# A change to a kernel

A Trainium2 kernel in Tile. Each change is traced through the code before it is run; then its result is given, and at the end why.

## The inputs

From the reference program:

~~~python
D_MODEL = 1024
BATCH = 1
SEQ = 1024
DEPTH = 1
GM_WIDTH = D_MODEL
GM_GROUPS = 8
GM_GROUP_DIM = GM_WIDTH // GM_GROUPS
GM_CHUNK = 128
SSM_D_INNER = 2 * D_MODEL
SSM_HEAD_DIM = 64
SSM_HEADS = SSM_D_INNER // SSM_HEAD_DIM
SSM_GROUPS = 8
SSM_HEADS_PER_GROUP = SSM_HEADS // SSM_GROUPS
SSM_STATE = 128
SSM_CONV = 4
SSM_CHUNK = 128
SSM_CONV_DIM = SSM_D_INNER + 2 * SSM_GROUPS * SSM_STATE
N_BRANCH = 2
SPLITS = (
    GM_WIDTH,
    2 * GM_WIDTH,
    3 * GM_WIDTH,
    3 * GM_WIDTH + SSM_D_INNER,
    3 * GM_WIDTH + SSM_D_INNER + SSM_CONV_DIM,
    3 * GM_WIDTH + SSM_D_INNER + SSM_CONV_DIM + SSM_HEADS,
    3 * GM_WIDTH + SSM_D_INNER + SSM_CONV_DIM + SSM_HEADS + D_MODEL,
)
N_IN = 3 * GM_WIDTH + SSM_D_INNER + SSM_CONV_DIM + SSM_HEADS + N_BRANCH * D_MODEL
EPS = 1e-6
kernel_name = "hybrid_gmlp_ssd_gated_merge"
_drawn_inputs = setup_inputs
def setup_inputs(seed: int = 0) -> dict:
    key = jax.random.key(seed)
    ks = jax.random.split(key, 24)
    nrm = jax.random.normal
    L, D = DEPTH, D_MODEL
    dt0 = jnp.exp(jax.random.uniform(ks[10], (L, SSM_HEADS), minval=np.log(1e-3), maxval=np.log(1e-1)))
    return {
        "x": nrm(ks[0], (BATCH, SEQ, D), jnp.float32),
        "c": nrm(ks[1], (BATCH, D), jnp.float32),
        "ada_w": nrm(ks[2], (L, D, 3 * D), jnp.float32) * D ** -0.5,
        "ada_b": 0.01 * nrm(ks[3], (L, 3 * D), jnp.float32),
        "norm_w": 1.0 + 0.1 * nrm(ks[4], (L, D), jnp.float32),
        "w_in": nrm(ks[5], (L, D, N_IN), jnp.float32) * D ** -0.5,
        "gm_ln_w": 1.0 + 0.1 * nrm(ks[6], (L, GM_WIDTH), jnp.float32),
        "gm_ln_b": 0.01 * nrm(ks[7], (L, GM_WIDTH), jnp.float32),
        "gm_ws": nrm(ks[8], (L, GM_GROUPS, GM_CHUNK, GM_CHUNK), jnp.float32) * GM_CHUNK ** -0.5,
        "gm_bs": 1.0 + 0.1 * nrm(ks[9], (L, GM_GROUPS, GM_CHUNK), jnp.float32),
        "conv_w": nrm(ks[11], (L, SSM_CONV, SSM_CONV_DIM), jnp.float32) * SSM_CONV ** -0.5,
        "conv_b": 0.01 * nrm(ks[12], (L, SSM_CONV_DIM), jnp.float32),
        "dt_bias": dt0 + jnp.log(-jnp.expm1(-dt0)),
        "a_log": jnp.log(jax.random.uniform(ks[13], (L, SSM_HEADS), minval=1.0, maxval=16.0)),
        "d_skip": 1.0 + 0.1 * nrm(ks[14], (L, SSM_HEADS), jnp.float32),
        "ssm_norm_w": 1.0 + 0.1 * nrm(ks[15], (L, SSM_D_INNER), jnp.float32),
        "w_proj_a": nrm(ks[16], (L, GM_WIDTH, D), jnp.float32) * GM_WIDTH ** -0.5,
        "w_proj_b": nrm(ks[17], (L, SSM_D_INNER, D), jnp.float32) * SSM_D_INNER ** -0.5,
        "w_out": nrm(ks[18], (L, D, D), jnp.float32) * D ** -0.5,
        "final_norm_w": 1.0 + 0.1 * nrm(ks[19], (D,), jnp.float32),
    }
def setup_inputs(seed=0):
    import zlib
    import numpy as np
    out = dict(_drawn_inputs(seed))
    spreads = {}
    factors = {'ada_b': 5.493,
     'gm_ln_w': 3.422,
     'gm_ln_b': 39.527,
     'conv_b': 24.003,
     'd_skip': 20.294,
     'gm_bs': 2.72}
    for name, (base, spread) in spreads.items():
        noise = np.random.default_rng([zlib.crc32(name.encode()), seed]).standard_normal(out[name].shape)
        drawn = base * np.exp(spread * noise) if base else spread * noise
        out[name] = __import__('jax').numpy.asarray(drawn.astype(out[name].dtype))
    for name, factor in factors.items():
        out[name] = (out[name] * factor).astype(out[name].dtype)
    return out
~~~

## The kernel

This version passes the check below. Parts that the changes do not touch are left out, as marked.

~~~python
from contextlib import ExitStack, nullcontext
import concourse.bass as bass
import concourse.tile as tile
from concourse import mybir
from concourse._compat import with_exitstack
from concourse.masks import make_identity
F32 = mybir.dt.float32
F32R = mybir.dt.float32r
I32 = mybir.dt.int32
AF = mybir.ActivationFunctionType
ALU = mybir.AluOpType
PSUM = bass.MemoryType.PSUM
DRAM = bass.MemoryType.DRAM
P = 128
D = 1024
S = 1024
KT = D // P
NCH = S // P
NG = 8
HPG = 4
NH = 32
HD = 64
EPS = 1e-6
COL_U, COL_V, COL_ZG = 0, 1024, 2048
COL_Z = 3072
COL_XBC = 5120
COL_DT = 9216
COL_GA, COL_GB = 9248, 10272
@with_exitstack
def hybrid_kernel(
    ctx: ExitStack,
    tc: tile.TileContext,
    x, c, ada_w, ada_b, norm_w, w_in, gm_ln_w, gm_ln_b, gm_ws, gm_bs, conv_w, conv_b,
    dt_bias, a_log, d_skip, ssm_norm_w, w_proj_a, w_proj_b, w_out, final_norm_w,
    out,
):
    nc = tc.nc
    V, A, G, PE = nc.vector, nc.scalar, nc.gpsimd, nc.tensor
    ctx.enter_context(nc.allow_non_contiguous_dma(reason="small parameter vectors"))
    x, out = x[0], out[0]
# ... lines 41 to 47 stand in the diff
    gate_d = dram.tile([1, D], F32, name="gate_d", tag="gate_d")
    th_d = dram.tile([2 * D, S], F32, name="th_d", tag="th_d")
    const = ctx.enter_context(tc.tile_pool(name="const", bufs=1))
    wtp = ctx.enter_context(tc.tile_pool(name="wtp", bufs=2))
    psum = ctx.enter_context(tc.tile_pool(name="psum", bufs=2, space=PSUM))
    def pj_tile(name):
        return psum.tile([P, 1024], F32, name=name, tag="pj", bufs=2)
    def tr_tile(name):
        return psum.tile([P, 512], F32, name=name, tag="tr", bufs=1)
    def cs_tile(name):
        return psum.tile([P, 512], F32, name=name, tag="cs", bufs=1)
    def y_tile(name):
        return psum.tile([P, 512], F32, name=name, tag="y", bufs=2)
    def cst(shape, name, dt=F32):
        return const.tile(shape, dt, name=name, tag=name)
    ident = cst([P, P], "ident")
    make_identity(nc, ident)
    ones = cst([P, P], "ones")
    G.memset(ones, 1.0)
# ... lines 67 to 74 stand in the diff
        for _ in range(3):
            V.tensor_mul(tmp, dst, dst)
            V.scalar_tensor_tensor(tmp, tmp, -0.5, v, op0=ALU.mult, op1=ALU.mult)
            V.scalar_tensor_tensor(dst, tmp, 1.5, dst, op0=ALU.add, op1=ALU.mult)
    def mm3(acc, l, r, first, last):
        (lh, ll), (rh, rl) = l, r
        PE.matmul(acc, lh, rh, start=first, stop=False)
        PE.matmul(acc, lh, rl, start=False, stop=False)
        PE.matmul(acc, ll, rh, start=False, stop=last)
    def f32(t):
        return t.bitcast(F32)
    def load(dst, src, pin=False):
        ins = nc.sync.dma_start(dst, src)
        if pin:
            tc.keep_in_program_order(ins)
    def load_w(src, k0, nk, col, name, pin=False):
        raw = wtp.tile([P, 1024], F32, name=f"r_{name}", tag="wraw", bufs=2)
        hi = wtp.tile([P, 1024], F32R, name=f"h_{name}", tag="whi", bufs=3)
        lo = wtp.tile([P, 1024], F32R, name=f"l_{name}", tag="wlo", bufs=3)
        v = [t[:, : nk * P].rearrange("p (k c) -> p k c", k=nk) for t in (raw, hi, lo)]
        load(v[0], src[k0 * P : (k0 + nk) * P, col : col + P].rearrange("(k p) c -> p k c", p=P), pin)
        A.copy(v[1], v[0])
        G.tensor_sub(v[2], v[0], f32(v[1]))
        return v[1], v[2]
    par = cst([P, P], "par")
    par2 = cst([P, P], "par2")
    cwt = cst([P, P], "cwt")
# ... lines 102 to 108 stand in the diff
    snw = par2[:, 32:48]
    lnw = par2[:, 48:56]
# ... lines 111 to 117 stand in the diff
    for k in range(KT):
        for hs_, nm in ((hhi, "hhi"), (hlo, "hlo")):
            hs_.append([hp.tile([P, 512], F32R, name=f"{nm}{k}_{h}", tag=f"{nm}{k}_{h}") for h in range(2)])
    with tc.tile_pool(name="p0", bufs=1, reuse_waits="tile") as p0:
        xt = [p0.tile([P, D], F32, name=f"x{t}", tag=f"x{t}") for t in range(NCH)]
# ... lines 123 to 125 left out
        for src, n in [(c, 8), (norm_w, 8), (ada_b, 24)]:
            load(pk[0][at : at + n, :], src[0].rearrange("(r q) -> r q", q=P), pin=True)
# ... lines 128 to 132 left out
        for k in range(KT):
# ... lines 134 to 142 left out
            for tag, dt, b in (("wraw", F32, 2), ("whi", F32R, 3), ("wlo", F32R, 3)):
                w = wtp.tile([P, 1024], dt, name=f"{tag}0_{k}", tag=tag, bufs=b)
                v.append(w[:, : NW * P])
            raw, hi, lo = v
            load(raw, w_in[k * P : (k + 1) * P, COL_GA : COL_GA + NW * P], pin=True)
            A.copy(hi, raw)
            G.tensor_sub(lo, raw, f32(hi))
            wk.append((hi, lo))
            if k == 0:
                load_x(range(4, NCH))
        V.memset(pkb[:, 0], 0.0)
        at = 0
        for src, n in [(conv_b, 32), (ssm_norm_w, 16), (gm_ln_w, 8), (gm_ln_b, 8)]:
            load(pkb[at : at + n, 0], src[0].rearrange("(r q) -> r q", q=P), pin=True)
            at += n
# ... lines 158 to 164 stand in the diff
        V.tensor_scalar_add(par[:, 24:32], par[:, 24:32], 1.0)
        A.activation(sc, par[:, 0:8], AF.Tanh, scale=0.5)
        V.scalar_tensor_tensor(sc, sc, 1.0, par[:, 0:8], op0=ALU.add, op1=ALU.mult)
        V.tensor_scalar_mul(sc, sc, 0.5)
        def chain(k):
            acc = p0.tile([P, 2, P], F32, name=f"acc{k}", tag="acc", bufs=3)
            if k:
                t = p0.tile([P, 2, P], F32, name=f"acct{k}", tag="acct", bufs=2)
                for i in range(NP):
                    o = t if i else acc
                    G.tensor_mul(o, aw[k][:, i], sc[:, i : i + 1].unsqueeze(2).to_broadcast([P, 2, P]))
                    if i:
                        G.tensor_add(acc, acc, t)
# ... lines 178 to 184 left out
        ssq = p0.tile([P, NCH], F32, name="ssq", tag="ssq")
# ... lines 186 to 196 left out
        accs = []
        for i in range(2):
            pt = pj_tile(f"p_f{i}")
# ... lines 200 to 212 left out
        def transposes(k):
            for h in range(2):
                px = tr_tile(f"px{k}_{h}")
# ... lines 216 to 223 left out
        def rows_of_h(k):
            md = mds[k]
            for h in range(2):
                xT, hh, hl = xTs[k, h], hhi[k][h], hlo[k][h]
# ... lines 228 to 230 left out
        def first_products(k):
            wh, wl = wk[k]
            for h in range(2):
                hh, hl = hhi[k][h], hlo[k][h]
                for i in range(NW):
                    for lw, r in ((wh, hh), (wl, hh), (wh, hl)):
                        PE.matmul(accs[i][h], lw[:, i * P : (i + 1) * P], r,
                                  start=(k == 0 and lw is wh and r is hh), stop=(k == KT - 1 and r is hl))
# ... lines 239 to 241 left out
        for k in range(KT):
            if k + 1 < KT:
                with tc.high_priority():
                    transposes(k + 1)
                    modulation(k + 1)
# ... lines 247 to 258 stand in the diff
            rh, rl = rows(k)
            for lw, r in ((wh, rh), (wh, rl), (wl, rh)):
                for h in range(2):
# ... lines 262 to 268 stand in the diff
            if k % 2:
                yield
    def tblock(src, col, name, rows, k0=0, nk=KT, pin=False, last=False):
        got = []
        for _ in tblock_units(src, col, name, rows, k0, nk, got.append, pin, last):
            pass
        return got[0]
    def hrows(k):
        return hhi[k], hlo[k]
    with tc.tile_pool(name="p1", bufs=1, reuse_waits="tile") as p1:
        def n4(name, dt=F32):
            return p1.tile([P, 1024], dt, name=name, tag="n4", bufs=10)
        def raw4(name):
            return p1.tile([P, 1024], F32, name=name, tag="nraw", bufs=2)
        def vz(name):
            return p1.tile([P, 1024], F32, name=name, tag="vz", bufs=8)
        def small(name, tag=None):
            return p1.tile([P, NCH * NH], F32, name=name, tag=tag or name)
        def nblock(parts, name, pin=False):
            w = sum(n for _, n in parts)
# ... lines 289 to 295 stand in the diff
                for col, n in parts:
                    load(
# ... lines 298 to 309 stand in the diff
            for k in range(KT):
                for j in range(2):
                    t = 2 * tp + j
                    ts_ = slice(t % 4 * P, (t % 4 + 1) * P)
                    mm3(ps[:, j * 512 : j * 512 + w],
# ... lines 315 to 344 stand in the diff
            V.tensor_copy((par2, cwt)[i], pp[:, i * P : (i + 1) * P])
        V.tensor_scalar_mul(snw, snw, 0.5)
        def dt_factors():
            n = NCH * NH
            e, q, pl = sp_e, sp_q, sp_p
            V.scalar_tensor_tensor(e, dtr, -1.0, dtr, op0=ALU.mult, op1=ALU.max)
            A.activation(e, e, AF.Exp, scale=-1.0)
            V.tensor_scalar_add(q, e, 2.0)
            V.reciprocal(q, q)
            V.tensor_mul(e, e, q)
            V.tensor_mul(q, e, e)
            V.tensor_scalar_mul(pl, q, 1.0 / 19)
            for m in (17, 15, 13, 11, 9, 7, 5, 3):
                V.scalar_tensor_tensor(pl, pl, 1.0 / m, q, op0=ALU.add, op1=ALU.mult)
            V.scalar_tensor_tensor(pl, pl, 1.0, e, op0=ALU.add, op1=ALU.mult)
            V.tensor_scalar(dtr, dtr, 0.0, 0.5, op0=ALU.max, op1=ALU.mult)
            V.tensor_add(dth, dtr, pl)
            A.activation(abc, abc, AF.Exp)
            V.tensor_scalar_mul(abc, abc, -2.0)
            V.tensor_mul(adt.rearrange("p (a b) -> p a b", a=NCH), dth.rearrange("p (a b) -> p a b", a=NCH),
                         abc.unsqueeze(1).to_broadcast([P, NCH, NH]))
# ... lines 366 to 389 stand in the diff
            for q in range(2):
                pw = tr_tile(f"pw{q}")
                for i in range(4):
                    PE.transpose(pw[:, i * P : (i + 1) * P], wsn[:, q * 4 + i, :], ident)
                V.tensor_copy(wst[:, q * 4 : q * 4 + 4, :], pw.rearrange("p (a b) -> p a b", a=4))
            for q in range(2):
                pr = cs_tile(f"prs{q}")
                PE.matmul(pr, ones, wst[:, q * 4 : q * 4 + 4, :].rearrange("p a b -> p (a b)"), start=True, stop=True)
                for i in range(4):
                    g = q * 4 + i
                    gs = slice(g * P, (g + 1) * P)
                    V.scalar_tensor_tensor(bsb[:, gs], pr[:, i * P : (i + 1) * P], lnb[:, g : g + 1], bsb[:, gs],
# ... lines 402 to 415 stand in the diff
                    ns = slice(n * 512, (n + 1) * 512)
                    PE.matmul(pg, ones, gacc[:, ns], start=True, stop=True)
# ... lines 418 to 434 stand in the diff
        for b in range(2):
# ... lines 436 to 441 stand in the diff
                    V.bn_stats(bst[:, t, b, :], vs)
                    if b:
                        V.bn_aggr(mv[:, t, :], bst[:, t])
                if b:
                    vv = p1.tile([P, 3, 2], F32, name=f"vv{tp}", tag="vv", bufs=2)
                    V.tensor_scalar_add(vv[:, 0, :], mv[:, 2 * tp : 2 * tp + 2, 1], EPS)
                    rsqrt(vv[:, 1, :], vv[:, 0, :], vv[:, 2, :])
                    for t in (2 * tp, 2 * tp + 1):
                        V.tensor_scalar(vn[t], vn[t], mv[:, t, 0:1], vv[:, 1, t % 2 : t % 2 + 1],
                                        op0=ALU.subtract, op1=ALU.mult)
        def mix(g, ug):
            ya = n4(f"ya{g}")
            gs = slice(g * P, (g + 1) * P)
# ... lines 455 to 465 left out
        for g in range(NG):
            ps = tblock(w_in, COL_U + g * P, f"u{g}", hrows, pin=True)
            ug = n4(f"ug{g}")
            A.activation(ug, ps, AF.Gelu_apprx_tanh)
            ps = tblock(w_in, COL_ZG + g * P, f"zg{g}", hrows, pin=True)
            tz = n4(f"tz{g}")
            A.activation(tz, ps, AF.Tanh, scale=0.5)
            V.scalar_tensor_tensor(tz, tz, 1.0, ps, op0=ALU.add, op1=ALU.mult)
            V.scalar_tensor_tensor(ug, tz, 0.5, ug, op0=ALU.mult, op1=ALU.mult)
            ugs.append(ug)
            if g:
                mix(g - 1, ugs[g - 1])
        mix(NG - 1, ugs[NG - 1])
    with tc.tile_pool(name="p2y", bufs=2, reuse_waits="tile") as p2y, \
# ... lines 480 to 486 stand in the diff
                                           op0=ALU.mult, op1=ALU.add)
                th = p2y.tile([P, S], F32, name=f"th_{name}", tag="th", bufs=2)
# ... lines 489 to 511 stand in the diff
            def prep(self, s):
                g, t = self.g, self.t
                nm = f"{g}_{s}"
                dcy = p2.tile([P, HPG, 2, P], F32, name=f"dcy{nm}", tag="dcy")
# ... lines 516 to 601 stand in the diff
                    else:
# ... lines 603 to 628 stand in the diff
        def fillers():
            gi = NW
            for g in range(NG):
                if g < NG - 1:
                    for _ in groups[g + 1].blocks():
                        yield g
                for _ in range(gates[g]):
                    for _ in gate_block(gi):
                        yield g
                    gi += 1
        fill = fillers()
        drawn = [0] * NG
        def draw(g, n):
            while drawn[g] < n:
                w = next(fill, None)
                if w is None:
                    return
                drawn[w] += 1
        for _ in groups[0].blocks():
# ... lines 648 to 666 stand in the diff
                with tc.high_priority():
                    groups[g].post(1)
            draw(g, units)
    hpool.__exit__(None, None, None)
    with tc.tile_pool(name="p4", bufs=1, reuse_waits="tile") as p4:
        def mtile(name, dt=F32):
            return p4.tile([P, S], dt, name=name, tag="m", bufs=17)
        def y8(name, odd):
            return p4.tile([P, S], F32R, name=name, tag="y9" if odd else "y8", bufs=8)
        passes = [(ya_d, w_proj_a, 0, q * 4) for q in range(2)]
        passes += [(yb_d, w_proj_b, 8, q * 4) for q in range(4)]
# ... lines 678 to 683 stand in the diff
            return p4.tile([P, S], F32, name=f"tg{pn}_{dd}", tag="tg", bufs=3)
# ... lines 685 to 700 stand in the diff
                wl = y8(f"wol{k}", k >= 4)
                A.copy(wh, wr)
                V.tensor_sub(wl, wr, f32(wh))
                wo.append((wh, wl))
# ... lines 705 to 707 left out
        ths.append(tg_tile(0, 0))
        for pn, (src, wsrc, th0, k0) in enumerate(passes):
            yhl = nxt
            for dd in range(KT):
                th = ths.pop() if ths else tg_tile(pn, dd)
                ps = tblock(wsrc, dd * P, f"m{pn}_{dd}", lambda k: halves(yhl[k]), k0, 4, pin=pn > 0 or dd > 2,
                            last=pn == 0 and 0 < dd < 3)
# ... lines 715 to 746 left out
        def out_product(ps, t, k, cs, ordered=False):
# ... lines 748 to 764 left out
            sq = p4.tile([P, 4], F32, name=f"sq{t}", tag="sq", bufs=2)
# ... lines 766 to 797 left out
def kernel(**inputs):
# ... lines 799 to 805 left out
    for name in _INS:
        a = _np.ascontiguousarray(inputs[name])
        arrays[f"in_{name}_dram"] = a
        args.append(nc.dram_tensor(f"in_{name}_dram", a.shape, _mybir.dt.from_np(a.dtype), kind="ExternalInput").ap())
    for i, (shape, dtype) in enumerate(_OUTS):
        dt = _mybir.dt.from_np(_np.dtype(dtype))
        args.append(nc.dram_tensor(f"out_{i}_dram", shape, dt, kind="ExternalOutput").ap())
# ... lines 813 to 817 left out
~~~

## The check

Each version is built for the chip and then run in the instruction-level simulator with its race detector on. The run must end, and the outputs must be finite and agree with the reference within bounds. A version can fail by a data race, a semaphore race, a deadlock, NaN or inf, wrong values, a read of memory that it has not written, or a refusal by the build. The simulator fills memory that was never written with NaN and refuses most reads of bytes that still belong to an earlier tile. Tile gives a tile its slot at its first write; tiles of one tag take their slots in the order in which the code first writes them, while other ready work may be reordered; a deadlock over slots is found when the kernel is built.

## Change 1, to the kernel above

~~~diff
--- before.py
+++ after.py
@@ -41,7 +41,8 @@
     ada_w, w_in, gm_ws, gm_bs = ada_w[0], w_in[0], gm_ws[0], gm_bs[0]
     w_proj_a, w_proj_b, w_out = w_proj_a[0], w_proj_b[0], w_out[0]
     dram = ctx.enter_context(tc.tile_pool(name="dram", bufs=1, space=DRAM))
-    sz_d = dram.tile([S, 2048], F32, name="sz_d", tag="sz_d")
+    ea_d = dram.tile([NH, S], F32, name="ea_d", tag="ea_d")
+    rs_d = dram.tile([NG, S], F32, name="rs_d", tag="rs_d")
     acs_d = dram.tile([NH, S], F32, name="acs_d", tag="acs_d")
     ya_d = dram.tile([D, S], F32, name="ya_d", tag="ya_d")
     yb_d = dram.tile([2 * D, S], F32, name="yb_d", tag="yb_d")
@@ -67,8 +68,8 @@
     tri = cst([P, P], "tri")
     G.affine_select(out=tri, in_=ones, compare_op=ALU.is_ge, fill=0.0, base=0,
                     pattern=[[1, P]], channel_multiplier=-1)
-    cmask = cst([P, P], "cmask")
-    G.tensor_scalar_mul(cmask, tri, 0.25)
+    nhalf = cst([P, NCH], "nhalf")
+    V.memset(nhalf, -0.5)
     def rsqrt(dst, v, tmp):
         V.tensor_scalar(dst.bitcast(I32), v.bitcast(I32), -0.5, float(0x5F3759DF),
                         op0=ALU.mult, op1=ALU.add)
@@ -102,7 +103,7 @@
     pkb = cst([P, 2, P], "pkb")
     dtb = cst([P, NH], "dtb")
     abc = cst([P, NH], "abc")
-    dsk = cst([P, NH], "dsk")
+    dskt = cst([P, 16], "dskt")
     sc = cst([P, KT], "sc")
     conv_wt = cwt.rearrange("p (k i) -> p k i", k=4)
     conv_bt = par2[:, 0:32]
@@ -111,7 +112,6 @@
     lnb = par2[:, 56:64]
     NW = 3
     NP = 2
-    NB = 1
     hpool = tc.tile_pool(name="hpool", bufs=1)
     hp = hpool.__enter__()
     hhi, hlo = [], []
@@ -158,7 +158,9 @@
         load(pkb[:, 1], conv_w[0].rearrange("k (i q) -> (k i) q", q=P), pin=True)
         load(dtb, dt_bias.to_broadcast([P, NH]), pin=True)
         load(abc, a_log.to_broadcast([P, NH]), pin=True)
-        load(dsk, d_skip.to_broadcast([P, NH]), pin=True)
+        for hh in range(2):
+            load(dskt[hh * HD : (hh + 1) * HD, :],
+                 d_skip.rearrange("o (i h) -> h o i", h=2)[hh].to_broadcast([HD, 16]), pin=True)
         pp = tr_tile("pp")
         PE.transpose(pp[:, 0:P], pk[0], ident)
         V.tensor_copy(par, pp[:, 0:P])
@@ -247,12 +249,13 @@
                     rows_of_h(k + 1)
             first_products(k)
     dth = cst([P, NCH * NH], "dth")
+    dthq = cst([P, NCH * NH], "dthq")
     dde = cst([P, NCH * NH], "dde")
-    ea4 = cst([P, NCH * NH], "ea4")
-    acs = cst([P, NCH * NH], "acs")
+    nacs = cst([P, NCH * NH], "nacs")
     cd = cst([P, NCH * NH], "cd")
-    V.tensor_scalar_mul(dsk, dsk, 0.5)
-    def tblock_units(src, col, name, rows, k0, nk, done, pin=False, last=False):
+    ssq = cst([P, NG * NCH], "ssq")
+    V.tensor_scalar_mul(dskt, dskt, 0.5)
+    def tblock_units(src, col, name, rows, k0, nk, done, pin=False, last=False, order=False):
         wh, wl = load_w(src, k0, nk, col, name, pin)
         ps = pj_tile(f"p_{name}")
         for k in range(nk):
@@ -262,7 +265,7 @@
                     first = k == 0 and lw is wh and r is rh
                     ins = PE.matmul(ps[:, h * 512 : (h + 1) * 512], lw[:, k, :], r[h],
                                     start=first, stop=(k == nk - 1 and lw is wl))
-                    if last and first:
+                    if order or (last and first):
                         tc.keep_in_program_order(ins)
             if k == nk - 1:
                 done(ps)
@@ -289,7 +292,7 @@
             his, los = [], []
             for k in range(0, KT, 2):
                 v = []
-                for t in (n4(f"nh_{name}_{k}", F32R), n4(f"nl_{name}_{k}", F32R), (vz if name == "b0" and k > 2 else raw4)(f"nr_{name}_{k}")):
+                for t in (n4(f"nh_{name}_{k}", F32R), n4(f"nl_{name}_{k}", F32R), raw4(f"nr_{name}_{k}")):
                     v.append(t[:, : 2 * w].rearrange("p (k c) -> p k c", k=2))
                 hi, lo, raw = v
                 at = 0
@@ -298,12 +301,11 @@
                         raw[:, :, at : at + n],
                         w_in[k * P : (k + 2) * P, col : col + n].rearrange("(k p) c -> p k c", p=P), pin)
                     at += n
-                splits.append(A.copy(hi, raw))
+                A.copy(hi, raw)
                 G.tensor_sub(lo, raw, f32(hi))
                 his += [hi[:, 0, :], hi[:, 1, :]]
                 los += [lo[:, 0, :], lo[:, 1, :]]
             return his, los, w
-        splits = []
         def nproducts(blk, tp, name):
             hi, lo, w = blk
             ps = pj_tile(f"n_{name}_{tp}")
@@ -315,30 +317,25 @@
                         (hhi[k][t // 4][:, ts_], hlo[k][t // 4][:, ts_]), (hi[k], lo[k]),
                         k == 0, k == KT - 1)
             return ps.rearrange("p (j w) -> p j w", j=2)
-        def zpart(ps, lo, w, zc, tp, name):
-            th = vz(f"zt_{name}_{tp}").rearrange("p (j w) -> p j w", j=2)[:, :, :w]
-            A.activation(th, ps[:, :, lo : lo + w], AF.Tanh, scale=0.5)
-            V.scalar_tensor_tensor(th, th, 1.0, ps[:, :, lo : lo + w], op0=ALU.add, op1=ALU.mult)
-            nc.scalar.dma_start(
-                sz_d[2 * tp * P : (2 * tp + 2) * P, zc : zc + w].rearrange("(j p) w -> p j w", p=P), th)
         sgs = [vz(f"sg{i}") for i in range(NW)]
         bsb = p1.tile([P, D], F32, name="bsb", tag="bsb")
         wst = p1.tile([P, NG, P], F32, name="wst", tag="wst")
         gacc = p1.tile([P, D], F32, name="gacc", tag="gacc")
         dtr, sp_e, sp_q, sp_p, adt = [small(n) for n in ("dtr", "sp_e", "sp_q", "sp_p", "adt")]
+        dtt = p1.tile([NH, S], F32, name="dtt", tag="vz", bufs=8)
         with tc.high_priority():
-            blk = nblock([(COL_DT, NH), (COL_Z, 256)], "b0", True)
-        with tc.issue_after(splits[NB].ins):
-            for i in range(NW):
-                for h in range(2):
-                    A.activation(sgs[i][:, h * 512 : (h + 1) * 512], accs[i][h], AF.Tanh, scale=0.5)
-                nc.scalar.dma_start(th_d[i * P : (i + 1) * P, :], sgs[i])
-        dtr3 = dtr.rearrange("p (a b) -> p a b", a=NCH)
-        for tp in range(4):
-            ps = nproducts(blk, tp, "b0")
-            V.tensor_tensor(dtr3[:, 2 * tp : 2 * tp + 2, :], ps[:, :, 0:NH],
-                            dtb.unsqueeze(1).to_broadcast([P, 2, NH]), op=ALU.add)
-            zpart(ps, NH, 256, 0, tp, "b0")
+            pdt = tblock(w_in, COL_DT, "dt", hrows, pin=True)
+        for i in range(NW):
+            for h in range(2):
+                A.activation(sgs[i][:, h * 512 : (h + 1) * 512], accs[i][h], AF.Tanh, scale=0.5)
+            nc.scalar.dma_start(th_d[i * P : (i + 1) * P, :], sgs[i])
+        V.tensor_copy(dtt, pdt[0:NH, :])
+        pt = y_tile("pdtt")
+        for ch in range(NCH):
+            PE.transpose(pt[:, ch * NH : (ch + 1) * NH], dtt[:, ch * P : (ch + 1) * P], ident[0:NH, 0:NH])
+        V.tensor_tensor(dtr.rearrange("p (a b) -> p a b", a=NCH),
+                        pt[:, 0 : NCH * NH].rearrange("p (a b) -> p a b", a=NCH),
+                        dtb.unsqueeze(1).to_broadcast([P, NCH, NH]), op=ALU.add)
         pp = tr_tile("pp1")
         for i in range(2):
             PE.transpose(pp[:, i * P : (i + 1) * P], pkb[:, i], ident)
@@ -366,24 +363,27 @@
             pa = y_tile("pacs")
             PE.matmul(pa[:, 0:n], tri, adt, start=True, stop=True)
             PE.matmul(pa[:, n : 2 * n], ones, adt, start=True, stop=True)
-            V.tensor_copy(acs, pa[:, 0:n])
+            V.tensor_scalar_mul(nacs, pa[:, 0:n], -1.0)
             A.activation(cd, pa[:, n : 2 * n], AF.Exp)
-            V.tensor_sub(dde, pa[:, n : 2 * n], acs)
+            V.tensor_add(dde, pa[:, n : 2 * n], nacs)
             A.activation(dde, dde, AF.Exp)
             V.tensor_mul(dde, dde, dth)
-            A.activation(ea4, acs, AF.Exp)
-            V.tensor_scalar_mul(ea4, ea4, 0.25)
-            act = p1.tile([NH, S], F32, name="act", tag="vz", bufs=8)
+            V.tensor_scalar_mul(dthq, dth, 0.25)
+            act = p1.tile([NH, S], F32, name="act", tag="n4", bufs=10)
+            eact = p1.tile([NH, S], F32, name="eact", tag="n4", bufs=10)
             for q in range(2):
                 pt = y_tile(f"pact{q}")
                 for i in range(4):
                     ch = q * 4 + i
-                    PE.transpose(pt[0:NH, i * P : (i + 1) * P], acs[:, ch * NH : (ch + 1) * NH], ident)
-                V.tensor_copy(act[:, q * 512 : (q + 1) * 512], pt[0:NH, :])
+                    PE.transpose(pt[0:NH, i * P : (i + 1) * P], nacs[:, ch * NH : (ch + 1) * NH], ident)
+                V.tensor_scalar_mul(act[:, q * 512 : (q + 1) * 512], pt[0:NH, :], -1.0)
             nc.scalar.dma_start(acs_d, act)
+            A.activation(eact, act, AF.Exp)
+            V.tensor_scalar_mul(eact, eact, 0.25)
+            nc.scalar.dma_start(ea_d, eact)
         def mix_weights():
             load(bsb, gm_bs.rearrange("g t -> (g t)").unsqueeze(0).to_broadcast([P, D]))
-            wsn = vz("wsn").rearrange("p (g s) -> p g s", g=NG)
+            wsn = n4("wsn").rearrange("p (g s) -> p g s", g=NG)
             load(wsn, gm_ws.rearrange("g t s -> t g s"))
             G.affine_select(out=wsn, in_=wsn, compare_op=ALU.is_ge, fill=0.0, base=0,
                             pattern=[[0, NG], [-1, P]], channel_multiplier=1)
@@ -402,14 +402,14 @@
                                            op0=ALU.mult, op1=ALU.add)
         def gate_part(ks):
             for k in ks:
-                w = vz(f"ag{k}")
+                w = n4(f"ag{k}")
                 load(w, ada_w[k * P : (k + 1) * P, 2048:3072])
                 if k == 0:
                     V.tensor_scalar_mul(gacc, w, sc[:, k : k + 1])
                 else:
                     V.scalar_tensor_tensor(gacc, w, sc[:, k : k + 1], gacc, op0=ALU.mult, op1=ALU.add)
             if ks[-1] == KT - 1:
-                gb = p1.tile([P, D], F32, name="gb", tag="vz", bufs=8)
+                gb = n4("gb")
                 load(gb, ada_b[:, 2048:3072].to_broadcast([P, D]))
                 for n in range(2):
                     pg = y_tile(f"pg{n}")
@@ -418,17 +418,6 @@
                     V.tensor_add(gb[:, ns], pg, gb[:, ns])
                 V.tensor_scalar_mul(gb, gb, 0.5)
                 nc.scalar.dma_start(gate_d, gb[0:1, :])
-        for b, (zc, w) in enumerate([(256, 512), (768, 512), (1280, 512), (1792, 256)]):
-            blk = nblock([(COL_Z + zc, w)], f"z{b}")
-            for tp in range(4):
-                ps = nproducts(blk, tp, f"z{b}")
-                zpart(ps, 0, w, zc, tp, f"z{b}")
-                if b == 0 and tp == 0:
-                    dt_factors()
-                if b == 1 and tp == 0:
-                    mix_weights()
-                if b == 2:
-                    gate_part([2 * tp, 2 * tp + 1])
         vn = [vz(f"vn{t}") for t in range(NCH)]
         mv = p1.tile([P, NCH, 2], F32, name="mv", tag="mv")
         bst = p1.tile([P, NCH, 2, 6], F32, name="bst", tag="bst")
@@ -436,6 +425,12 @@
             blk = nblock([(COL_V + b * 512, 512)], f"v{b}")
             for tp in range(4):
                 ps = nproducts(blk, tp, f"v{b}")
+                if b == 0 and tp == 0:
+                    dt_factors()
+                if b == 0 and tp == 2:
+                    mix_weights()
+                if b == 1:
+                    gate_part([2 * tp, 2 * tp + 1])
                 for t in (2 * tp, 2 * tp + 1):
                     vs = vn[t][:, b * 512 : (b + 1) * 512]
                     A.activation(vs, ps[:, t % 2, :], AF.Gelu_apprx_tanh)
@@ -480,7 +475,7 @@
             tc.tile_pool(name="p2", bufs=2, reuse_waits="tile") as p2:
         def conv_silu(i, name, out_, key):
             def done(ps):
-                ac = p2.tile([P, S], F32, name=f"ac_{name}", tag="ac", bufs=9)
+                ac = p2.tile([P, S], F32, name=f"ac_{name}", tag="ac", bufs=8)
                 A.activation(ac, ps, AF.Identity, scale=conv_wt[:, 3, i : i + 1], bias=conv_bt[:, i : i + 1])
                 for s in (1, 2, 3):
                     V.scalar_tensor_tensor(ac[:, s:], ps[:, : S - s], conv_wt[:, 3 - s, i : i + 1], ac[:, s:],
@@ -489,23 +484,38 @@
                 A.activation(th, ac, AF.Tanh, scale=0.5)
                 V.scalar_tensor_tensor(ac, th, 1.0, ac, op0=ALU.add, op1=ALU.mult)
                 out_[key] = ac
-            return tblock_units(w_in, COL_XBC + i * P, name, hrows, 0, KT, done)
+            return tblock_units(w_in, COL_XBC + i * P, name, hrows, 0, KT, done, order=True)
         def gate_block(i):
             def done(ps):
                 th = p2y.tile([P, S], F32, name=f"sg{i}", tag="th", bufs=2)
                 A.activation(th, ps, AF.Tanh, scale=0.5)
                 nc.scalar.dma_start(th_d[i * P : (i + 1) * P, :], th)
-            return tblock_units(w_in, (COL_GA if i < 8 else COL_GB) + (i % 8) * P, f"g{i}", hrows, 0, KT, done)
+            return tblock_units(w_in, (COL_GA if i < 8 else COL_GB) + (i % 8) * P, f"g{i}", hrows, 0, KT, done,
+                                order=True)
+        def z_block(g, j, out_):
+            def done(ps):
+                th = p2y.tile([P, S], F32, name=f"tz{g}_{j}", tag="th", bufs=2)
+                A.activation(th, ps, AF.Tanh, scale=0.5)
+                if j == 0:
+                    out_["z"] = p2.tile([P, 2, S], F32, name=f"sz{g}", tag="sz", bufs=2)
+                V.scalar_tensor_tensor(out_["z"][:, j], th, 1.0, ps, op0=ALU.add, op1=ALU.mult)
+            return tblock_units(w_in, COL_Z + (2 * g + j) * P, f"z{g}_{j}", hrows, 0, KT, done, order=True)
+        def mm(*a):
+            tc.keep_in_program_order(PE.matmul(*a, start=True, stop=True))
+        def tp(*a):
+            tc.keep_in_program_order(PE.transpose(*a))
         class Group:
             def __init__(self, g):
                 self.g, self.t, self.pre = g, {}, {}
-                self.st, self.yz, self.ssq = None, {}, None
+                self.st, self.yz = None, None
             def blocks(self):
                 g = self.g
                 yield from conv_silu(24 + g, f"c{g}", self.t, "c")
                 yield from conv_silu(16 + g, f"b{g}", self.t, "b")
                 yield from conv_silu(2 * g, f"x0_{g}", self.t, "x0")
                 yield from conv_silu(2 * g + 1, f"x1_{g}", self.t, "x1")
+                yield from z_block(g, 0, self.t)
+                yield from z_block(g, 1, self.t)
             def fac(self, t, s):
                 g = self.g
                 return t.rearrange("p (c h) -> p c h", h=NH)[:, 2 * s : 2 * s + 2, HPG * g : HPG * (g + 1)]
@@ -516,86 +526,63 @@
                 load(
                     dcy.rearrange("p h i l -> p h (i l)"),
                     acs_d[HPG * g : HPG * (g + 1), s * 256 : (s + 1) * 256].unsqueeze(0).to_broadcast([P, HPG, 256]))
-                sub = self.fac(acs, s)
+                ea = p2.tile([P, 2, 256], F32, name=f"ea{nm}", tag="ea")
+                for j in range(2):
+                    for hh in range(2):
+                        h = HPG * g + 2 * j + hh
+                        load(ea[hh * HD : (hh + 1) * HD, j, :],
+                             ea_d[h : h + 1, s * 256 : (s + 1) * 256].to_broadcast([HD, 256]))
+                d8 = dcy.rearrange("p h i l -> p (h i) l")
+                G.affine_select(out=d8, in_=d8, compare_op=ALU.is_ge, fill=-1e30, base=0,
+                                pattern=[[0, 2 * HPG], [1, P]], channel_multiplier=-1)
+                sub = self.fac(nacs, s)
                 for i in range(2):
                     for h in range(HPG):
-                        V.tensor_scalar(dcy[:, h, i, :], dcy[:, h, i, :], sub[:, i, h : h + 1], 0.0,
-                                        op0=ALU.subtract, op1=ALU.min)
-                A.activation(dcy, dcy, AF.Exp)
+                        A.activation(dcy[:, h, i, :], dcy[:, h, i, :], AF.Exp, bias=sub[:, i, h : h + 1])
                 px = tr_tile(f"px{nm}")
                 pc = cs_tile(f"pc{nm}")
                 for i in range(2):
                     tsl = slice((2 * s + i) * P, (2 * s + i + 1) * P)
-                    PE.matmul(pc[:, i * P : (i + 1) * P], t["b"][:, tsl], t["c"][:, tsl], start=True, stop=True)
-                    PE.transpose(pc[:, 256 + i * P : 256 + (i + 1) * P], t["b"][:, tsl], ident)
-                    PE.transpose(px[:, i * 256 : i * 256 + P], t["x0"][:, tsl], ident)
-                    PE.transpose(px[:, i * 256 + P : i * 256 + 256], t["x1"][:, tsl], ident)
-                cbm = p2.tile([P, 2, P], F32, name=f"cbm{nm}", tag="cbm", bufs=1)
-                V.tensor_mul(cbm, pc[:, 0:256].rearrange("p (i l) -> p i l", i=2),
-                             cmask.unsqueeze(1).to_broadcast([P, 2, P]))
-                bn = []
-                for x_ in "hl":
-                    bn.append(p2.tile([P, 256], F32R, name=f"bn{x_}{nm}", tag=f"bn{x_}"))
-                A.copy(bn[0], pc[:, 256:512])
-                V.tensor_sub(bn[1], pc[:, 256:512], f32(bn[0]))
-                cc = None
-                if True:
-                    c2 = t["c"][:, s * 256 : (s + 1) * 256]
-                    cc = [p2.tile([P, 256], F32R, name=f"cc{x_}{nm}", tag=f"cc{x_}") for x_ in "hl"]
-                    A.copy(cc[0], c2)
-                    G.tensor_sub(cc[1], c2, f32(cc[0]))
+                    mm(pc[:, i * P : (i + 1) * P], t["b"][:, tsl], t["c"][:, tsl])
+                    tp(pc[:, 256 + i * P : 256 + (i + 1) * P], t["b"][:, tsl], ident)
+                    tp(px[:, i * 256 : i * 256 + P], t["x0"][:, tsl], ident)
+                    tp(px[:, i * 256 + P : i * 256 + 256], t["x1"][:, tsl], ident)
+                cb = p2.tile([P, 512], F32, name=f"cb{nm}", tag="cb")
+                A.copy(cb, pc)
+                bn = cb[:, 256:512]
                 xn = p2.tile([P, 512], F32, name=f"xn{nm}", tag="xn")
                 A.copy(xn, px)
                 d3 = dcy.rearrange("p h i l -> p h (i l)")
-                cb3 = cbm.rearrange("p i l -> p (i l)").unsqueeze(1).to_broadcast([P, HPG, 256])
-                V.tensor_mul(d3, d3, cb3)
+                V.tensor_mul(d3, d3, cb[:, 0:256].unsqueeze(1).to_broadcast([P, HPG, 256]))
                 x4 = xn.rearrange("p (i h w) -> p i h w", i=2, h=HPG)
-                res = []
-                dskb = dsk[:, HPG * g : HPG * (g + 1)].unsqueeze(1).to_broadcast([P, 2, HPG])
-                for tag, f in (("xd", self.fac(dth, s)), ("xk", dskb)):
-                    o = p2.tile([P, 512], F32, name=f"{tag}{nm}", tag=tag)
-                    G.tensor_mul(o.rearrange("p (i h w) -> p i h w", i=2, h=HPG), x4,
-                                 f.unsqueeze(3).to_broadcast([P, 2, HPG, HD]))
-                    res.append(o)
+                xd = p2.tile([P, 512], F32, name=f"xd{nm}", tag="xd")
+                G.tensor_mul(xd.rearrange("p (i h w) -> p i h w", i=2, h=HPG), x4,
+                             self.fac(dthq, s).unsqueeze(3).to_broadcast([P, 2, HPG, HD]))
                 ne = 1 if s == 3 else 2
-                xe = [p2.tile([P, 512], F32R, name=f"xe{x_}{nm}", tag=f"xe{x_}")[:, : ne * 256] for x_ in "hl"]
                 G.tensor_mul(x4[:, :ne], x4[:, :ne],
                              self.fac(dde, s)[:, :ne].unsqueeze(3).to_broadcast([P, ne, HPG, HD]))
-                A.copy(xe[0], xn[:, : ne * 256])
-                G.tensor_sub(xe[1], xn[:, : ne * 256], f32(xe[0]))
-                res += [xe, cc]
-                szt = p2.tile([P, 2, 256], F32, name=f"sz{nm}", tag="sz")
-                load(
-                    szt, sz_d[s * 256 : (s + 1) * 256, g * 256 : (g + 1) * 256].rearrange("(i p) w -> p i w", p=P))
-                self.pre[s] = (dcy, bn, res, szt)
+                self.pre[s] = (dcy, bn, xd, xn, ea)
             def main(self, ch):
                 g, s, i = self.g, ch // 2, ch % 2
                 nm = f"{g}_{ch}"
-                dcy, bn, (xd, xk, xe, cc), szt = self.pre[s]
+                dcy, bn, xd, xe, ea = self.pre[s]
+                t = self.t
+                tsl = slice(ch * P, (ch + 1) * P)
                 v3 = lambda t: t.rearrange("p (h w) -> p h w", h=HPG)
+                j2 = lambda t: t.rearrange("p (j l) -> p j l", j=2)
                 hb = lambda t: self.fac(t, s)[:, i].unsqueeze(2).to_broadcast([P, HPG, HD])
                 i2 = slice(i * 256, (i + 1) * 256)
                 yp = y_tile(f"yp{nm}")
+                if ch:
+                    for j in range(2):
+                        mm(yp[:, 256 + j * P : 256 + (j + 1) * P], self.st[:, j * P : (j + 1) * P], t["c"][:, tsl])
                 for h in range(HPG):
-                    PE.matmul(yp[:, h * HD : (h + 1) * HD], dcy[:, h, i, :],
-                              xd[:, i * 256 + h * HD : i * 256 + (h + 1) * HD], start=True, stop=True)
-                if i == 0:
-                    self.yz[s] = p2y.tile([P, 512], F32, name=f"yz{nm}", tag="yz", bufs=3)
-                yz = self.yz[s][:, i2]
-                if ch:
-                    mm3(yp[:, 256:512], [c_[:, i * P : (i + 1) * P] for c_ in cc], self.shl, True, True)
-                    V.tensor_tensor(v3(yz), v3(yp[:, 256:512]), hb(ea4), op=ALU.mult)
-                    G.tensor_add(yz, yz, xk[:, i2])
-                    V.tensor_add(yz, yp[:, 0:256], yz)
-                else:
-                    V.tensor_add(yz, yp[:, 0:256], xk[:, i2])
-                G.tensor_mul(yz, yz, szt[:, i, :])
-                if ch % 4 == 0:
-                    self.ssq = p2.tile([P, 4], F32, name=f"ssq{nm}", tag="ssq")
-                A.activation(szt[:, i, :], yz, AF.Square, accum_out=self.ssq[:, ch % 4 : ch % 4 + 1])
+                    j, hh = h // 2, h % 2
+                    mm(yp[hh * HD : (hh + 1) * HD, j * P : (j + 1) * P],
+                       xd[:, i * 256 + h * HD : i * 256 + (h + 1) * HD], dcy[:, h, i, :])
                 if ch < NCH - 1:
                     sp = cs_tile(f"sp{nm}")
-                    mm3(sp[:, 0:256], [b_[:, i * P : (i + 1) * P] for b_ in bn], [x_[:, i2] for x_ in xe], True, True)
+                    mm(sp[:, 0:256], bn[:, i * P : (i + 1) * P], xe[:, i2])
                     s2 = p2.tile([P, 256], F32, name=f"st{nm}", tag="st", bufs=2)
                     if self.st is None:
                         V.tensor_copy(s2, sp[:, 0:256])
@@ -603,26 +590,36 @@
                         G.tensor_mul(v3(s2), v3(self.st), hb(cd))
                         V.tensor_add(s2, s2, sp[:, 0:256])
                     self.st = s2
-                    self.shl = [p2.tile([P, 256], F32R, name=f"st{x_}{nm}", tag=f"st{x_}") for x_ in "hl"]
-                    A.copy(self.shl[0], s2)
-                    (G if ch % 2 else V).tensor_sub(self.shl[1], s2, f32(self.shl[0]))
+                if ch % 4 == 0:
+                    self.yz = p2y.tile([P, 2, 512], F32, name=f"yz{nm}", tag="yz")
+                yz = self.yz[:, :, (ch % 4) * P : (ch % 4 + 1) * P]
+                y1 = p2.tile([P, 2, P], F32, name=f"y1{nm}", tag="y1")
+                for j in range(2):
+                    V.scalar_tensor_tensor(y1[:, j], t[f"x{j}"][:, tsl], dskt[:, 2 * g + j : 2 * g + j + 1],
+                                           yp[:, j * P : (j + 1) * P], op0=ALU.mult, op1=ALU.add)
+                if ch:
+                    m = p2.tile([P, 2, P], F32, name=f"ym{nm}", tag="ym")
+                    V.tensor_tensor(m, j2(yp[:, 256:512]), ea[:, :, i * P : (i + 1) * P], op=ALU.mult)
+                    G.tensor_add(y1, y1, m)
+                G.tensor_mul(yz, y1, t["z"][:, :, tsl])
             def post(self, q):
                 g = self.g
                 nm = f"{g}_{q}"
-                rr = p2.tile([P, 2, 4], F32, name=f"rr{nm}", tag="rr")
-                V.tensor_scalar(self.ssq, self.ssq, 1.0 / 1024, EPS, op0=ALU.mult, op1=ALU.add)
-                rsqrt(rr[:, 0], self.ssq, rr[:, 1])
-                yzs = [self.yz[2 * q + i // 2][:, (i % 2) * 256 : (i % 2) * 256 + 256] for i in range(4)]
+                for j in range(2):
+                    nc.scalar.dma_start(
+                        yb_d[(2 * g + j) * P : (2 * g + j + 1) * P, q * 512 : (q + 1) * 512], self.yz[:, j])
+                sq = p2y.tile([P, 2, 512], F32, name=f"sq{nm}", tag="sq", bufs=1)
+                A.activation(sq, self.yz, AF.Square)
+                G.tensor_add(sq[:, 0], sq[:, 0], sq[:, 1])
+                pq = tr_tile(f"pq{nm}")
                 for i in range(4):
-                    V.tensor_scalar_mul(yzs[i], yzs[i], rr[:, 0, i : i + 1])
-                for j in range(2):
-                    py = tr_tile(f"py{nm}_{j}")
-                    for i in range(4):
-                        PE.transpose(py[:, i * P : (i + 1) * P], yzs[i][:, j * P : (j + 1) * P], ident)
-                    yt = p2y.tile([P, 512], F32, name=f"yt{nm}_{j}", tag="yt")
-                    A.mul(yt, py, snw[:, 2 * g + j : 2 * g + j + 1])
-                    nc.scalar.dma_start(
-                        yb_d[(2 * g + j) * P : (2 * g + j + 1) * P, q * 512 : (q + 1) * 512], yt)
+                    mm(pq[:, i : i + 1], sq[:, 0, i * P : (i + 1) * P], ones[:, 0:1])
+                V.tensor_scalar(ssq[:, g * NCH + q * 4 : g * NCH + q * 4 + 4], pq[:, 0:4], 1.0 / 1024, EPS,
+                                op0=ALU.mult, op1=ALU.add)
+                if q == 1:
+                    c8 = slice(g * NCH, (g + 1) * NCH)
+                    G.tensor_tensor(ssq[:, c8], ssq[:, c8], nhalf, op=ALU.pow)
+                    nc.scalar.dma_start(rs_d[g].rearrange("(c p) -> p c", p=P), ssq[:, c8])
         groups = [Group(g) for g in range(NG)]
         gates = [7 if g == NG - 1 else 1 for g in range(NG)]
         gates[-1] = 16 - NW - sum(gates[:-1])
@@ -648,19 +645,20 @@
             pass
         groups[0].prep(0)
         for g in range(NG):
-            units = (16 if g < NG - 1 else 0) + 4 * gates[g]
+            own = 24 if g < NG - 1 else 0
+            units = own + 4 * gates[g]
             steps = []
             for s in range(4):
+                steps.append((groups[g].main, 2 * s, 0))
                 n = 4 * g + s + 1
                 if n < 4 * NG:
-                    steps.append((groups[n // 4].prep, n % 4, 16 if n // 4 > g else 0))
+                    steps.append((groups[n // 4].prep, n % 4, 18 if n // 4 > g else 0))
+                steps.append((groups[g].main, 2 * s + 1, 0))
                 if s % 2 == 0 and 4 * g + s:
                     m = 4 * g + s - 1
                     steps.append((groups[m // 4].post, m % 4 // 2, 0))
-                steps.append((groups[g].main, 2 * s, 0))
-                steps.append((groups[g].main, 2 * s + 1, 0))
             for k, (f, a, need) in enumerate(steps):
-                draw(g, max(need, units * (k + 1) // len(steps)))
+                draw(g, max(need, units * k // len(steps)))
                 with tc.high_priority():
                     f(a)
             if g == NG - 1:
@@ -678,6 +676,7 @@
         mt = [mtile(f"mt{i}") for i in range(KT)]
         mhl = []
         ths = []
+        rb = [None]
         def halves(pair):
             return [[t[:, h * 512 : (h + 1) * 512] for h in range(2)] for t in pair]
         def tg_tile(pn, dd):
@@ -685,16 +684,22 @@
         def operand(pn, i):
             src, _, _, k0 = passes[pn]
             yh, yl = nx1 if (pn, i) == (1, 0) else [y8(f"y{v}{pn}_{i}", pn % 2) for v in "hl"]
-            yr = p4.tile([P, S], F32, name=f"yr{pn}_{i}", tag="yr", bufs=4)
+            yr = p4.tile([P, S], F32, name=f"yr{pn}_{i}", tag="yr", bufs=3)
             load(yr, src[(k0 + i) * P : (k0 + i + 1) * P, :], True)
+            if src is yb_d:
+                n = k0 + i
+                if n % 2 == 0:
+                    rb[0] = p4.tile([P, S], F32, name=f"rb{n}", tag="rb", bufs=1)
+                    load(rb[0], rs_d[n // 2 : n // 2 + 1, :].to_broadcast([P, S]), True)
+                V.scalar_tensor_tensor(yr, yr, snw[:, n : n + 1], rb[0], op0=ALU.mult, op1=ALU.mult)
             (A.copy if pn else V.tensor_copy)(yh, yr)
-            V.tensor_sub(yl, yr, f32(yh))
+            (G if pn else V).tensor_sub(yl, yr, f32(yh))
             return yh, yl
         gate = p4.tile([P, D], F32, name="gate", tag="gate")
         wo = []
         def out_weights(ks):
             for k in ks:
-                wr = p4.tile([P, D], F32, name=f"wor{k}", tag="yr", bufs=4)
+                wr = p4.tile([P, D], F32, name=f"wor{k}", tag="yr", bufs=3)
                 load(wr, w_out[k * P : (k + 1) * P, :], True)
                 G.tensor_mul(wr, wr, gate)
                 wh = y8(f"woh{k}", k >= 4)
~~~

### Trace

1. Inventory, in diff order.
 - DRAM: `sz_d` goes; `ea_d` [32,1024] and `rs_d` [8,1024] come.
 - Constants: `cmask`, `dsk`, `ea4`, `acs` and `NB` go; `nhalf`, `dskt`, `dthq`, `nacs` and `ssq` [128,64] come.
 - `tblock_units` gains `order`.
 - p1: dt now comes from a `tblock`, copied to `dtt` (tag "vz") and transposed through a y bank. The z blocks go. `act`, `eact`, `wsn`, `ag*` and `gb` use tag "n4".
 - p2: "ac" 9 to 8 buffers; `z_block` with tag "sz"; `prep`, `main` and `post` rewritten; tiles `ea`, `cb`, `y1`, `ym`, `yz` [128,2,512] and `sq`.
 - Step list: order of `main`, `prep`, `post` and the draw counts change.
 - p4: "yr" 4 to 3, a new "rb", normalisation moved into `operand`.

2. `dskt`: two loads cover partitions 0-63 and 64-127. Column i holds head 2i+hh; `main` reads column 2g+j, hence head 4g+2j+hh, which matches the row half. Written fully before `V.tensor_scalar_mul(dskt, dskt, 0.5)`.

3. dt block. `tblock(w_in, COL_DT, ...)` reads columns 9216 to 9343, inside the matrix. Rows 0-31 of `pdt` are dt. Each transpose takes [32,128] with a 32x32 identity and gives [128,32]; eight fill 256 columns of one bank. Does `pdt` starve for a pj slot, since `p_f0` and `p_f1` hold both? The `A.activation(sgs[i]...)` reads free them and depend on nothing in `pdt`; only the load is pinned. That closes.

4. p1 slots. vz: three `sgs`, then `dtt`, then eight `vn` over 8 slots; `vn4` onward needs `sgs` or `dtt` released, by the store to `th_d` and by the transposes, both independent of `vn`. n4: v0 takes 8, `act` and `eact` make 10. `wsn` is the eleventh: it needs one of the ten gone, such as `act`, which ends with `nc.scalar.dma_start(acs_d, act)` and the Exp into `eact`. Neither waits for `wsn`. In v1, 8 tiles plus the `ag` tiles fit, each released by its `gacc` update. Closed.

5. Signs. `nacs` is minus the cumulative sum; `dde = total + nacs` is the old difference; `act` is negated back. In `prep`, Exp receives acs[l] with bias minus acs[p]. The select keeps l - p >= 0 and fills -1e30, whose Exp is 0. `dthq` carries the 0.25 that `cmask` carried, and `eact` carries the one of `ea4`.

6. PSUM in `main`. For head h, output is `yp[hh*64:(hh+1)*64, j*128:...]`, K=128, 64 output rows: start partition 0 or 64, a legal column tile. Every matmul is a lone start/stop group, so clearing the bank's bits over its quadrants harms nothing; the PSUM page of the Trainium skill says only bits are cleared, not data. The y bank has one reader engine, VectorE, and one PSUM input per instruction. Legal.

7. ac and sz slots. A group holds four "ac" tiles and one "sz" through main(7). Group g+1 is drawn during g, so 8 and 2 are live; group g+2's first write comes after g's last `main`. With the PE order pinned, every slot needed is freed by earlier code. `own = 24` matches six blocks of four yields. The first sixteen units deliver c, b, x0, x1, so `need` 18 covers prep(0). No cycle.

8. p2 space: "ac" loses 4 KiB. The removed split tiles outweigh `sz`, `ea`, `cb`, `y1`, `ym` and `sq`. p4 trades one "yr" for one "rb". No growth.

9. The `yz` handoff. The writer is:
 `if ch % 4 == 0: self.yz = p2y.tile([P, 2, 512], ...)`
 `yz = self.yz[:, :, (ch % 4) * P : (ch % 4 + 1) * P]`
 The reader is `post(q)`, which uses plain `self.yz`, with q in the DRAM column and the `ssq` index. Earlier, `self.yz[s]` was a dictionary keyed by s. Does each `post` meet the tile of its own half?

10. Run the step list for g=0.
 - s=0: main(0) makes tile Y0; prep(1); main(1); no post, as 4*g+s is 0.
 - s=1: main(2), prep(2), main(3). Y0 is now complete.
 - s=2: main(4). 4 % 4 is 0, so `self.yz` becomes a new tile Y1, and its columns 0-127 are written. Then prep(3), then main(5) writes columns 128-255. Then m = 4*0+2-1 = 1, so `groups[0].post(0)`.
 At that call `self.yz` is Y1. The former list put the post before main(2s); the new list appends it after both mains.

11. What does post(0) read? `yb_d[..., 0:512]` from `self.yz[:, j]`, all 512 columns, and `A.activation(sq, self.yz, AF.Square)` on the whole tile. Columns 256-511 of Y1 are written only by main(6) and main(7), in s=3, later in program order. Can reordering put those writes first? They follow the reads on the same bytes, a write after a read that Tile keeps. So the reads must come first and meet 256 unwritten columns in both j halves.

12. Could those bytes have been written by a previous holder? For g=0, Y0 and Y1 are the first two tiles of a two-buffer tag, so Y1 is its slot's first tile of this tag. Below it lies never-written memory or the remains of earlier pools. Either way the read is of bytes not written by this tile. A middle group, g=3, repeats it: post(0) meets the tile from main(4), over the slot's former holder. The last, g=7, does too. post(1) is sound: at s=0 of g+1, groups[g].yz is complete, and the final call follows main(7).

13. Even apart from that, Y0 is never stored, so chunks 0-3 of `yb_d` would carry chunks 4-5. That is later than the refused read.

14. Remaining places. `G.tensor_tensor(... op=ALU.pow)` on [128,8] SBUF operands: the Trainium skill does not say whether GpSimd takes pow; both inputs and the output are SBUF, so no PSUM rule is broken. `rs_d[g]` is written once after q=1 and read in p4 by a broadcast load. `rb` is made at even n and reused at odd n within the same pass, since k0 is a multiple of 4. `sq` with one buffer is released by the `pq` matmuls. None of these comes ahead of step 11.

15. Weighing: the unwritten read in group 0's post(0) is certain on every schedule, since the Python reference was rebound at main(4) before the post was emitted. A build refusal over pow is only possible. The forecast is a failure by a read of memory not written by its tile; NaN or wrong values would be consequences.

Verdict before the run: it reads memory that it has not written, or goes out of bounds (chance of passing: 4 in 100).

### Result

The version read memory that it had not written, or went out of bounds.

~~~text
RuntimeError: Attempt to read data for sbuf tensor yz0_4_3295 (id: 348) accessed memory that's potentially conflicting with
  - vn2_837 (line 287, id: 156)
~~~

## Trying a fix

Steps 10 to 12 found this fault: `yz0_4` is the tile that main(4) of group 0 creates, and `vn2`, from `vz` at line 287, is the earlier holder beneath its unwritten columns. Each half needs its own binding until `post(q)`, which keeps the new step order.

~~~diff
--- before.py
+++ after.py
@@ -508,5 +508,5 @@
             def __init__(self, g):
                 self.g, self.t, self.pre = g, {}, {}
-                self.st, self.yz = None, None
+                self.st, self.yz = None, {}
             def blocks(self):
                 g = self.g
@@ -592,6 +592,6 @@
                     self.st = s2
                 if ch % 4 == 0:
-                    self.yz = p2y.tile([P, 2, 512], F32, name=f"yz{nm}", tag="yz")
-                yz = self.yz[:, :, (ch % 4) * P : (ch % 4 + 1) * P]
+                    self.yz[ch // 4] = p2y.tile([P, 2, 512], F32, name=f"yz{nm}", tag="yz")
+                yz = self.yz[ch // 4][:, :, (ch % 4) * P : (ch % 4 + 1) * P]
                 y1 = p2.tile([P, 2, P], F32, name=f"y1{nm}", tag="y1")
                 for j in range(2):
@@ -608,7 +608,7 @@
                 for j in range(2):
                     nc.scalar.dma_start(
-                        yb_d[(2 * g + j) * P : (2 * g + j + 1) * P, q * 512 : (q + 1) * 512], self.yz[:, j])
+                        yb_d[(2 * g + j) * P : (2 * g + j + 1) * P, q * 512 : (q + 1) * 512], self.yz[q][:, j])
                 sq = p2y.tile([P, 2, 512], F32, name=f"sq{nm}", tag="sq", bufs=1)
-                A.activation(sq, self.yz, AF.Square)
+                A.activation(sq, self.yz[q], AF.Square)
                 G.tensor_add(sq[:, 0], sq[:, 0], sq[:, 1])
                 pq = tr_tile(f"pq{nm}")
~~~

Now `post(0)` reads the tile filled by main(0) to main(3), and `post(1)` the other. Two buffers suffice: the first half is released before the next group's main(0), the second before its main(4). No tile grows. What remains is a fault hidden behind this stop: the `pow` on GpSimd, the normalisation moved into `operand`, or the single `rb` buffer. The printed code shows none, so a pass is likelier than not. Chance of passing: 80 in 100.

The patched version passed the check.

The run confirms the cause: with each half bound under its own key, the check passes (the patched version was not run on a chip). The patch cures the fault, since `post(q)` now reads the half it stores. It gives up nothing of the change: the step order, the tile shape and the two buffers stay. All three hunks belong to one change of binding, and none was tested alone. By the code, emitting the post before `main(2 * s)`, as the former list did, would mend it too (not run), but would take back part of the new step order.

## Why change 1 failed

The deciding rule comes from the code: a Python attribute names the last tile bound to it when the call is emitted. Before the change, the keys of `self.yz[s]` kept `post` on its own tiles. A chip would be harmed too (not run): `yb_d` columns 0 to 511 of the group would receive chunks 4 and 5 and stale bytes, and the sums of squares would be wrong.

The trace in hindsight. The forecast was right. Step 10 decided it, and step 11 counted the unwritten columns. Step 8 is false: "The removed split tiles outweigh". In KiB per partition, bn 4, cc 4, xe 8 and the split st 4 make 20, while the new sz 16, ea 4, cb 4, y1 2, ym 2 and sq 4 make 32. Its conclusion holds only with the rest: cbm 1, xk 4, the old sz 4, the old yz 6, yt 4 and one ac 4 bring removals to 43, against 40 with the new yz 8. Step 7 overstates one count: `t["b"]` is last read in prep(3), so a group holds three "ac" tiles, not four, through main(7); its conclusion stands. The open question of step 12, what lies below, is settled by `vn2`. The `pow` doubt of step 14 is settled for the check by the patched version, which keeps it. Step 13's lost first tile is the same fault; the patched version stores it.

To carry over. When a dictionary of tiles becomes one attribute, or the place of its consumer in a step list moves, run the list by hand and check which tile the attribute names, and how much of it is written, at each consumer call.
